# A change to a kernel

A Trainium2 kernel in Tile. Each change is traced through the code before it is run; then its result is given, and at the end why.

## The inputs

From the reference program:

~~~python
D_MODEL = 1024
BATCH = 1
SEQ = 1024
DEPTH = 1
HEAD_DIM = 64
N_HEADS_NA = 8
N_HEADS_DIL = 8
N_HEADS = N_HEADS_NA + N_HEADS_DIL
D_NA = N_HEADS_NA * HEAD_DIM
D_DIL = N_HEADS_DIL * HEAD_DIM
D_MIX = D_NA + D_DIL
D_FF = 2816
GRID_W = 64
NA_KH = 8
NA_KW = 16
NA_COL_BLOCK = 16
NA_COL_SPAN = 32
DIL_PATTERNS = ((128, 1), (512, 4), (2048, 16))
DIL_QBLOCK = 128
T5_BUCKETS = 32
T5_MAX_DIST = 1024
NORM_EPS = 1e-6
MASK_VALUE = -1e30
kernel_name = 'hybrid_na_dilated_macaron_layer'
_drawn_inputs = setup_inputs
def setup_inputs(seed: int = 0) -> dict:
    key = jax.random.key(seed)
    ks = jax.random.split(key, 20)
    def nrm(k, shape, scale):
        return jax.random.normal(k, shape, jnp.float32) * scale
    def gain(k, shape):
        return 1.0 + 0.05 * jax.random.normal(k, shape, jnp.float32)
    return {
        'x': nrm(ks[0], (BATCH, SEQ, D_MODEL), 1.0),
        'ffn1_pre_g': gain(ks[1], (DEPTH, D_MODEL)),
        'ffn1_w_gate': nrm(ks[2], (DEPTH, D_MODEL, D_FF), D_MODEL ** -0.5),
        'ffn1_w_up': nrm(ks[3], (DEPTH, D_MODEL, D_FF), D_MODEL ** -0.5),
        'ffn1_w_down': nrm(ks[4], (DEPTH, D_FF, D_MODEL), D_FF ** -0.5),
        'ffn1_post_g': gain(ks[5], (DEPTH, D_MODEL)),
        'mix_pre_g': gain(ks[6], (DEPTH, D_MODEL)),
        'w_qkv': nrm(ks[7], (DEPTH, D_MODEL, 3 * D_MIX), D_MODEL ** -0.5),
        'na_rel_bias': nrm(ks[8], (DEPTH, N_HEADS_NA, 2 * NA_KH - 1, 2 * NA_KW - 1), 0.5),
        't5_rel_bias': nrm(ks[9], (N_HEADS_DIL, T5_BUCKETS), 0.5),
        'na_out_g': gain(ks[10], (DEPTH, D_NA)),
        'dil_out_g': gain(ks[11], (DEPTH, D_DIL)),
        'w_out': nrm(ks[12], (DEPTH, D_MIX, D_MODEL), D_MIX ** -0.5),
        'mix_post_g': gain(ks[13], (DEPTH, D_MODEL)),
        'ffn2_pre_g': gain(ks[14], (DEPTH, D_MODEL)),
        'ffn2_w_gate': nrm(ks[15], (DEPTH, D_MODEL, D_FF), D_MODEL ** -0.5),
        'ffn2_w_up': nrm(ks[16], (DEPTH, D_MODEL, D_FF), D_MODEL ** -0.5),
        'ffn2_w_down': nrm(ks[17], (DEPTH, D_FF, D_MODEL), D_FF ** -0.5),
        'ffn2_post_g': gain(ks[18], (DEPTH, D_MODEL)),
    }
def setup_inputs(seed=0):
    import zlib
    import numpy as np
    out = dict(_drawn_inputs(seed))
    spreads = {}
    factors = {'ffn2_post_g': 3.675}
    for name, (base, spread) in spreads.items():
        noise = np.random.default_rng([zlib.crc32(name.encode()), seed]).standard_normal(out[name].shape)
        drawn = base * np.exp(spread * noise) if base else spread * noise
        out[name] = jnp.asarray(drawn.astype(out[name].dtype))
    for name, factor in factors.items():
        out[name] = (out[name] * factor).astype(out[name].dtype)
    return out
~~~

## The kernel

This version passes the check below. Parts that the changes do not touch are left out, as marked.

~~~python
from collections import deque
from contextlib import ExitStack
import numpy as np
import concourse.bass as bass
import concourse.tile as tile
from concourse import mybir
from concourse.masks import make_identity
F32 = mybir.dt.float32
F32R = mybir.dt.float32r
I32 = mybir.dt.int32
AF = mybir.ActivationFunctionType
ALU = mybir.AluOpType
PSUM = bass.MemoryType.PSUM
SEQ, D, DFF = 1024, 1024, 2816
P, T = 128, 512
KD = D // P
PARTS = ((0, 12), (12, 22))
EPS = 1e-6
NEG = -1e30
NP = 4
RW = 132
QK_ORDER = (4, 5, 6, 7, 0, 1, 2, 3)
class Ctx:
    def __init__(self, tc):
        self.tc, self.nc = tc, tc.nc
        self.todo = deque()
        self.late = deque()
    def tick(self, n=1):
        for _ in range(min(n, len(self.todo))):
            self.todo.popleft()()
    def flush(self):
        self.tick(len(self.todo))
    def after(self, task, depth=2):
        self.late.append(task)
        while len(self.late) > depth:
            self.late.popleft()()
class Weights:
    AHEAD = 2
    def __init__(self, c, srcs):
        self.c, self.srcs, self.ready = c, deque(srcs), deque()
    def fetch(self):
        c, nc = self.c, self.c.nc
        raw = c.wp.tile([P, 1024], F32, tag="raw", name="wraw")
        nc.sync.dma_start(raw, self.srcs.popleft())
        hi = c.wp.tile([P, 1024], F32R, tag="hi", name="whi")
        nc.scalar.copy(hi, raw)
        lo = c.wp.tile([P, 1024], F32R, tag="lo", name="wlo")
        nc.vector.tensor_sub(lo, raw, hi.bitcast(F32))
        self.ready.append((hi, lo))
    def next(self):
        while self.srcs and len(self.ready) <= self.AHEAD:
            self.fetch()
        return self.ready.popleft()
def down_srcs(wd):
    for _ in range(2):
        for f0, f1 in PARTS:
            yield from nat_srcs(wd, f0 // 2, f1 // 2)
def nat_srcs(w, i0, i1):
    for g in range(2):
        for i in range(i0, i1):
            yield w[g, i]
def qkv_srcs(wqk, wv):
    for _ in range(2):
        yield from nat_srcs(wv, 0, KD // 2)
        for p in QK_ORDER:
            yield wqk[p]
            yield wqk[8 + p]
def rstd_of(c, ss, n, scale):
    nc = c.nc
    v, y, e = [c.small.tile([P, 1], F32, tag=t, name=t) for t in ("v", "y", "e")]
    if ss.shape[1] == 2:
        nc.vector.tensor_add(v, ss[:, 0:1], ss[:, 1:2])
        ss = v
    nc.vector.tensor_scalar(v, ss, 1.0 / n, EPS, op0=ALU.mult, op1=ALU.add)
    nc.vector.tensor_scalar(y.bitcast(I32), v.bitcast(I32), 1, None, op0=ALU.logical_shift_right)
    nc.vector.tensor_scalar(y.bitcast(I32), y.bitcast(I32), -1.0, float(0x5F3759DF), op0=ALU.mult, op1=ALU.add)
    for i in range(3):
        nc.vector.scalar_tensor_tensor(e, y, v, y, op0=ALU.mult, op1=ALU.mult)
        s = scale if i == 2 else 1.0
        nc.vector.tensor_scalar(e, e, -0.5 * s, 1.5 * s, op0=ALU.mult, op1=ALU.add)
        nc.vector.tensor_mul(y, y, e)
    return y
def sumsq(c, x, ss):
    junk = c.xp.tile([P, D], F32, tag="xn", name="junk")
    c.nc.scalar.activation(junk[:, :x.shape[-1]], x, AF.Square, accum_out=ss)
def transpose_in(c, x, hi, lo, tag="tr", pool=None):
    nc = c.nc
    ps = (pool or c.pst).tile([P, 4, P], F32, tag=tag, name="trp")
    for j in range(4):
        nc.tensor.transpose(ps[:, j, :], x[:, j * P:(j + 1) * P], c.ident)
    nc.scalar.copy(hi, ps)
    nc.vector.tensor_sub(lo, ps, hi.bitcast(F32))
def prep_tile(c, x, t, gain, xhi, xlo):
    ss = c.small.tile([P, 1], F32, tag="ss", name="ss")
    sumsq(c, x, ss)
    r = rstd_of(c, ss, D, 1.0)
    xn = c.xp.tile([P, D], F32, tag="xn", name="xn")
    c.nc.vector.scalar_tensor_tensor(xn, x, r, gain, op0=ALU.mult, op1=ALU.mult)
    cols = slice(t * P, (t + 1) * P)
    for q in range(2):
        k = slice(4 * q, 4 * q + 4)
        transpose_in(c, xn[:, q * T:(q + 1) * T], xhi[:, k, cols], xlo[:, k, cols])
def load_gain(c, g):
    t = c.xp.tile([P, D], F32, tag="gain", name="gain")
    c.nc.gpsimd.dma_start(t, g.broadcast_to([P, D]))
    return t
def mm3(c, out, ahi, alo, bhi, blo, start, stop, resumed=False):
    mm = c.nc.tensor.matmul
    mm(out, ahi, bhi, start=start, stop=False, skip_group_check=resumed)
    mm(out, ahi, blo, start=False, stop=False, skip_group_check=resumed)
    mm(out, alo, bhi, start=False, stop=stop, skip_group_check=resumed)
def gemm_t(c, xhi, xlo):
    hi, lo = c.w.next()
    ps = c.psm.tile([P, T], F32, tag="mm", name="mmp")
    for k in range(KD):
        sl = slice(k * P, (k + 1) * P)
        mm3(c, ps, hi[:, sl], lo[:, sl], xhi[:, k, :], xlo[:, k, :], k == 0, k == KD - 1)
    return ps
def gemm_nat(c, lhs, sink):
    n = len(lhs)
    for dmh in range(2):
        acc = [c.psm.tile([P, T], F32, tag="mm", name="accp") for _ in range(4)]
        def mms(t, k, w):
            (ghi, glo), (hi, lo) = lhs[k], w
            sl, ws = slice(t * P, (t + 1) * P), slice(k % 2 * T, k % 2 * T + T)
            mm3(c, acc[t], ghi[:, sl], glo[:, sl], hi[:, ws], lo[:, ws], k == 0, k == n - 1)
        for i in range(n // 2 - 2):
            w = c.w.next()
            for k in (2 * i, 2 * i + 1):
                for t in range(4):
                    mms(t, k, w)
            c.tick()
        last = [(k, w) for k0 in (n - 4, n - 2) for w in [c.w.next()] for k in (k0, k0 + 1)]
        for t in range(4):
            for k, w in last:
                mms(t, k, w)
            sink(t, dmh, acc[t])
            if t % 2:
                c.tick()
class Products:
    ORDER = ("B11", "B21", "B22", "T1", "T3", "T2", "T4")
    def __init__(self, c, xa, xb):
        self.c, self.xa, self.xb, self.ops = c, xa, xb, {}
    def operand(self, name, xs, col):
        c, nc = self.c, self.c.nc
        op = (self.xa if name in self.ORDER[:2] else self.xb).tile([P, 4, 2, T], F32R, tag="k", name="xo")
        self.ops[name] = [op[:, k] for k in range(4)]
        for k in range(4):
            o = op[:, k]
            ps = c.pst.tile([P, 4, P], F32, tag="tr", name="trp")
            for t in range(4):
                nc.tensor.transpose(ps[:, t, :], xs[:, t, col + k * P:col + (k + 1) * P], c.ident)
            ps = ps.rearrange("p a b -> p (a b)")
            nc.scalar.copy(o[:, 0], ps)
            nc.vector.tensor_sub(o[:, 1], ps, o[:, 0].bitcast(F32))
    def first(self, a):
        self.operand("B11", a, 0)
        self.operand("B21", a, T)
    def rest(self, a, b):
        nc = self.c.nc
        a1, a2, b1, b2 = a[:, :, :T], a[:, :, T:], b[:, :, :T], b[:, :, T:]
        self.operand("B22", b, T)
        nc.vector.tensor_sub(a1, b1, a1)
        self.operand("T1", a, 0)
        nc.gpsimd.tensor_sub(b1, b2, b1)
        nc.vector.tensor_sub(b2, b2, a1)
        self.operand("T2", b, T)
        nc.vector.tensor_sub(a2, a2, b2)
        self.operand("T3", b, 0)
        self.operand("T4", a, T)
    def weights(self, src):
        c, nc = self.c, self.c.nc
        r = []
        for f in range(2):
            t = c.gw.tile([P, 2, T], F32, tag="raw", name="graw", bufs=4)
            nc.sync.dma_start(t.rearrange("p a b -> p (a b)"), src[f])
            r.append(t)
        (a11, a12), (a21, a22) = [(t[:, 0], t[:, 1]) for t in r]
        def split(x):
            o = c.gw.tile([P, 2, T], F32R, tag="op", name="wop", bufs=8)
            nc.scalar.copy(o[:, 0], x)
            nc.vector.tensor_sub(o[:, 1], x, o[:, 0].bitcast(F32))
            return o
        yield split(a11)
        yield split(a12)
        s = [c.gw.tile([P, 2, T], F32, tag="s", name="s", bufs=2) for _ in range(2)]
        s1, s2, s3, s4 = s[0][:, 0], s[0][:, 1], s[1][:, 0], s[1][:, 1]
        nc.gpsimd.tensor_add(s1, a21, a22)
        nc.gpsimd.tensor_sub(s2, s1, a11)
        yield split(s2)
        nc.gpsimd.tensor_sub(s3, a11, a21)
        yield split(s3)
        yield split(s1)
        nc.vector.tensor_sub(s4, a12, s2)
        yield split(s4)
        yield split(a22)
    def product(self, w, name, bank, start):
        for k, x in enumerate(self.ops[name]):
            sl = slice(k * P, (k + 1) * P)
            mm3(self.c, bank, w[:, 0, sl], w[:, 1, sl], x[:, 0], x[:, 1], start and k == 0, k == 3, not start)
    def matrix(self, src, tmp, out):
        c, nc = self.c, self.c.nc
        ws = self.weights(src)
        a, b, d = tmp
        def bank():
            return c.psm.tile([P, T], F32, tag="mm", name="mmp")
        x = bank()
        self.product(next(ws), "B11", x, True)
        nc.scalar.copy(a, x)
        yield
        y = bank()
        self.product(next(ws), "B21", y, True)
        out(0, 0, y, a)
        yield
        self.product(next(ws), "T2", x, False)
        nc.scalar.copy(b, x)
        yield
        z = bank()
        self.product(next(ws), "T3", z, True)
        yield
        self.product(next(ws), "T1", x, False)
        nc.scalar.copy(d, x)
        out(1, 1, z, d)
        yield
        self.product(next(ws), "B22", x, False)
        out(0, 1, x, None)
        yield
        self.product(next(ws), "T4", z, False)
        out(1, 0, z, b)
        yield
def gate_up(c, pr, wg, wu, gd):
    nc = c.nc
    def matrices():
        for p in range(DFF // (2 * P)):
            t = c.kp.tile([P, 8, T], F32, tag="k", name="g")
            g = [t[:, 2 * i:2 * i + 2] for i in range(2)]
            tmp = [t[:, i] for i in range(4, 8)]
            def gate(i, j, ps, sb, g=g):
                if sb is None:
                    nc.scalar.activation(g[i][:, j], ps, AF.Silu)
                    return
                nc.vector.tensor_add(g[i][:, j], ps, sb)
                nc.scalar.activation(g[i][:, j], g[i][:, j], AF.Silu)
            def up(i, j, ps, sb, g=g, p=p):
                if sb is not None:
                    nc.vector.tensor_add(sb, ps, sb)
                    nc.gpsimd.tensor_mul(g[i][:, j], g[i][:, j], sb)
                else:
                    nc.vector.tensor_mul(g[i][:, j], g[i][:, j], ps)
                if (i, j) in ((0, 1), (1, 0)):
                    nc.sync.dma_start(gd[2 * p + i], g[i])
            yield pr.matrix(wg[p], tmp[0:3], gate)
            yield pr.matrix(wu[p], (tmp[3], tmp[0], tmp[2]), up)
    prev = None
    for m in matrices():
        next(m)
        if prev:
            next(prev)
        next(m)
        if prev:
            next(prev)
        for _ in range(3):
            next(m)
        prev = m
    next(prev)
    next(prev)
def down_half(c, h, gd, gain, finish):
    nc = c.nc
    hs = c.kp.tile([P, 4, D], F32, tag="k", name="hs")
    ss = [c.small.tile([P, 2], F32, tag=f"fss{t}", name="fss") for t in range(4)]
    for pi, (f0, f1) in enumerate(PARTS):
        g = []
        for f in range(f0, f1):
            if (f - f0) % 4 == 0:
                g4 = c.kp.tile([P, 4, 2, T], F32R, tag="k", name="g4")
            raw = c.gr.tile([P, T], F32, tag="gr", name="gr")
            nc.gpsimd.dma_start(raw, gd[f][:, h])
            ghl = g4[:, (f - f0) % 4]
            nc.scalar.copy(ghl[:, 0], raw)
            nc.vector.tensor_sub(ghl[:, 1], raw, ghl[:, 0].bitcast(F32))
            g.append((ghl[:, 0], ghl[:, 1]))
        def sink(t, dmh, ps):
            o = hs[:, t, dmh * T:(dmh + 1) * T]
            if pi == 0:
                nc.scalar.copy(o, ps)
            else:
                nc.vector.tensor_add(o, ps, o)
                sumsq(c, o, ss[t][:, dmh:dmh + 1])
                nc.gpsimd.tensor_mul(o, o, gain[:, dmh * T:(dmh + 1) * T])
        gemm_nat(c, g, sink)
    for t in range(4):
        finish(t, hs[:, t, :], ss[t])
def bias_consts():
    d = np.arange(-255, 256)
    def bucket(rel):
        n = np.abs(rel)
        large = 8 + (np.log(np.maximum(n, 1) / 8.0) / np.log(128.0) * 8).astype(np.int64)
        large = np.minimum(large, 15)
        return np.where(rel > 0, 16, 0) + np.where(n < 8, n, large)
    onehot = np.zeros((32, 1022), np.float32)
    onehot[bucket(d), np.arange(511)] = 1.0
    onehot[bucket(4 * d), 511 + np.arange(511)] = 1.0
    lncount = np.empty((1, 1022), np.float32)
    lncount[0, :511] = np.where(np.abs(d) <= 64, 0.0, NEG)
    cnt = (np.abs(d) <= 64).astype(np.int64) + (d % 4 == 0)
    lncount[0, 511:] = np.where(cnt > 0, np.log(np.maximum(cnt, 1)), NEG)
    c = np.arange(P) % 8
    e = np.arange(8)
    m = np.zeros((P, 16, 3, 8), np.float32)
    m[:, :, 0] = np.where(e[None] >= c[:, None], 0.0, NEG)[:, None]
    m[:, :, 2] = np.where(e[None] < c[:, None], 0.0, NEG)[:, None]
    return onehot, lncount, m.reshape(P, 384)
def build_bias(c, rel, t5, onehot, lncount):
    nc = c.nc
    stk = c.dr.tile([8, 8, 15, 24], F32, name="stk")
    t5t = c.small.tile([32, 8], F32, tag="t5", name="t5t", bufs=1)
    nc.gpsimd.dma_start(t5t, t5.rearrange("h b -> b h"))
    for i in range(2):
        oh = c.xp.tile([P, D], F32, tag="xn", name="oh")
        cols = slice(511 * i, 511 * i + 511)
        nc.gpsimd.dma_start(oh[:32, :511], onehot[:, cols])
        lc = c.xp.tile([P, D], F32, tag="xn", name="lc")
        nc.gpsimd.dma_start(lc[:8, :511], lncount[:, cols].broadcast_to([8, 511]))
        ps = c.pst.tile([P, 4, P], F32, tag="tr", name="tabp").rearrange("p a b -> p (a b)")
        nc.tensor.matmul(ps[:8, :511], t5t, oh[:32, :511], start=True, stop=True)
        nc.vector.tensor_add(lc[:8, :511], ps[:8, :511], lc[:8, :511])
        g = c.gab[i]
        dst = bass.AP(tensor=g.tensor, offset=g.offset, ap=[[P * 640, 8], [641, P], [1, 511]])
        nc.gpsimd.dma_start(dst, lc[:8, :511].unsqueeze(1).broadcast_to([8, P, 511]))
    neg = c.xp.tile([P, D], F32, tag="xn", name="neg")
    nc.gpsimd.memset(neg[:, :384], NEG)
    nc.gpsimd.dma_start(c.nb.rearrange("h p r e -> p h (r e)"), neg[:, :384].unsqueeze(1).broadcast_to([P, 8, 384]))
    for cc in range(8):
        nc.gpsimd.dma_start(stk[cc], rel[:, :, 7 - cc:31 - cc])
    for r in range(16):
        r0 = min(max(r - 4, 0), 8)
        nc.gpsimd.dma_start(c.nb[:, r * 8:r * 8 + 8, r0:r0 + 8, :].rearrange("h c r e -> c h (r e)"),
                            stk[:, :, r0 - r + 7:r0 - r + 15, :].rearrange("c h r e -> c h (r e)"))
def qkv_half(c, h, xhi, xlo):
    nc = c.nc
    def sink(t, g, ps):
        vt = c.ev.tile([P, T], F32, tag="vt", name="vt")
        nc.scalar.copy(vt, ps)
        nc.gpsimd.dma_start(c.v[g][h * T + t * P:h * T + (t + 1) * P, :], vt)
    gemm_nat(c, [(xhi[:, k, :], xlo[:, k, :]) for k in range(KD)], sink)
    for p in QK_ORDER:
        for kind in range(2):
            ps = gemm_t(c, xhi, xlo)
            e = c.ev.tile([P, 2, T], F32R, tag="qk", name="qk")
            strip = kind == 0 and p < NP
            if kind == 0:
                sc = c.ev.tile([P, T], F32, tag="qs", name="qs")
                if strip:
                    nc.scalar.activation(sc.rearrange("p (s r c) -> p r s c", r=8, s=8),
                                         ps.rearrange("p (r s c) -> p r s c", r=8, s=8), AF.Copy, scale=0.125)
                else:
                    nc.scalar.activation(sc, ps, AF.Copy, scale=0.125)
            else:
                sc = ps
            nc.scalar.copy(e[:, 0], sc)
            nc.vector.tensor_sub(e[:, 1], sc, e[:, 0].bitcast(F32))
            d = c.qk[p][kind]
            for j in range(2):
                if strip:
                    dst = d[j].rearrange("p (s r c) -> p s (r c)", s=8, r=16)[:, :, h * 64:h * 64 + 64]
                    nc.gpsimd.dma_start(dst, e[:, j].bitcast(F32).rearrange("p (s x) -> p s x", s=8))
                else:
                    nc.gpsimd.dma_start(d[j, :, h * T:(h + 1) * T], e[:, j].bitcast(F32))
            c.tick()
def load_stack(c, p, hd):
    nc = c.nc
    st = c.kp.tile([P, 3, SEQ], F32R, tag="k", name="st")
    rows = slice(hd * 64, hd * 64 + 64)
    q, k = c.qk[p]
    for u in range(2):
        dst = slice(u * 64, u * 64 + 64)
        nc.gpsimd.dma_start(st[dst, 0, :], q[u, rows, :])
        nc.gpsimd.dma_start(st[dst, 1:3, :], k[:, rows, :].rearrange("j p n -> p j n"))
    return st
def softmax_rows(c, ps, bias, s, ex, pout, neg, den):
    c.nc.vector.tensor_tensor_reduce(out=s, in0=ps, in1=bias, scale=-1.0, scalar=3e38,
                                     op0=ALU.add, op1=ALU.min, accum_out=neg)
    c.nc.scalar.activation(pout, ex, AF.Exp, bias=neg, scale=-1.0, accum_out=den)
def transpose_blocks(c, src, n, eng):
    nc = c.nc
    ps = c.pspt.tile([P, 4, P], F32, tag="pt", name="ptp")
    for j in range(n):
        nc.tensor.transpose(ps[:, j, :], src[:, j * P:(j + 1) * P], c.ident)
    pt = c.ptp.tile([P, 4, P], F32, tag="pt", name="pt")
    (nc.scalar.copy if eng else nc.vector.tensor_copy)(pt[:, :n], ps[:, :n])
    return pt
class DilPair:
    def __init__(self, c, p, og):
        self.c, self.p, self.pi, self.og = c, p, p - NP, og
        nc, pi = c.nc, self.pi
        self.va = c.op.tile([P, 11, P], F32, tag="va", name="va")
        self.vb = c.vp.tile([P, 4, 2, P], F32, tag="vb", name="vb")
        v = c.v[1][:, pi * P:(pi + 1) * P]
        nc.sync.dma_start(self.va[:, 0:7], v[64:960, :].rearrange("(u p) f -> p u f", p=P))
        nc.sync.dma_start(self.va[:, 7:9], v[0:256, :].rearrange("(u p) f -> p u f", p=P))
        nc.sync.dma_start(self.va[:, 9:11], v[768:1024, :].rearrange("(u p) f -> p u f", p=P))
        for ci in range(4):
            nc.sync.dma_start(self.vb[:, ci], v.rearrange("(j i c) f -> c i j f", j=2, c=4)[ci])
    def outputs(self):
        c = self.c
        self.oa = c.op.tile([P, 8, P], F32, tag="oa", name="oa")
        self.sa = c.op.tile([P, 8, 4], F32, tag="sa", name="sa")
        self.ob = c.op.tile([P, 8, RW], F32, tag="ob", name="ob")
    def bias(self, hd):
        c, nc = self.c, self.c.nc
        g = c.gp.tile([P, 2, 384], F32, tag="g", name="g")
        for i in range(2):
            nc.sync.dma_start(g[:, i], c.gab[i][2 * self.pi + hd, :, 127:511])
        return g
    def head(self, hd, st, g):
        for part in (1, 0):
            for quad in range(2):
                self.quad(hd, st, g, part, quad)
    def quad(self, hd, st, g, part, quad):
        c, nc = self.c, self.c.nc
        po = []
        for un in range(2):
            ps = c.pss.tile([P, 2, 256], F32, tag="s", name="sp")
            s = c.pp.tile([P, 2, 256], F32, tag="s", name="s")
# ... lines 425 to 446 left out
    def outs(self, hd, part, quad, un, s, po):
        c, nc = self.c, self.c.nc
        if un == 0:
            po.append(c.pso.tile([P, 4, P], F32, tag="o", name="po"))
# ... lines 451 to 468 left out
    def regroup(self):
        c, nc = self.c, self.c.nc
        d = c.ob[self.pi]
        for ci in range(4):
            nc.sync.dma_start(d.rearrange("(j i c) w -> c i j w", j=2, c=4)[ci], self.ob[:, 2 * ci:2 * ci + 2, :])
        self.obn = c.op.tile([P, 8, RW], F32, tag="obn", name="obn")
        nc.sync.dma_start(self.obn, d.rearrange("(b p) w -> p b w", p=P))
        c.todo.append(lambda: None)
        c.todo.append(self.merge)
    def merge(self):
        c, nc, sa, obn = self.c, self.c.nc, self.sa, self.obn
        w = c.op.tile([P, 2, 8, 2], F32, tag="w", name="w")
        mn = c.op.tile([P, 8, 2], F32, tag="mn", name="mn")
# ... lines 482 to 486 left out
        dn = c.op.tile([P, 2, 8, 2], F32, tag="dn", name="dn")
# ... lines 488 to 493 left out
        def bc(i):
            return w[:, i].unsqueeze(3).broadcast_to([P, 8, 2, 64])
        def hv(a):
            return a.rearrange("p b (h f) -> p b h f", h=2)
# ... lines 498 to 501 left out
def na_v(c, p):
    vs = c.vp.tile([P, 8, P], F32, tag="vb", name="vs")
    src = c.v[0][:, p * P:(p + 1) * P].rearrange("(r s c) f -> r c s f", r=16, s=8)
    for r in range(16):
        c.nc.sync.dma_start(vs[r * 8:r * 8 + 8], src[r])
    return vs
def na_bias(c, p, hd):
    nb = c.gp.tile([P, 2, 384], F32, tag="g", name="nb")
    c.nc.sync.dma_start(nb[:, 0], c.nb[2 * p + hd].rearrange("p r e -> p (r e)"))
    c.nc.gpsimd.tensor_add(nb[:, 1], nb[:, 0], c.cmask)
    return nb
def na_head(c, p, hd, og, vs, st, nb, done):
    nc = c.nc
    kv = [st[:, 1 + i].rearrange("p (r w) -> p r w", r=16) for i in range(2)]
    for s in range(8):
        if s % 4 == 0:
            stt = c.at.tile([P, 2, 4], F32, tag="st", name="stt", bufs=3)
# ... lines 519 to 523 left out
        ps = c.pss.tile([P, 512], F32, tag="s", name="sp")
# ... lines 525 to 529 left out
        sb = c.pp.tile([P, 384], F32, tag="s", name="sb")
        pb = c.pp.tile([P, 384], F32, tag="pb", name="pb")
# ... lines 532 to 535 left out
        def outs(s=s, u=u, k0=k0, n=n, pb=pb, stt=stt, po=po):
            if u == 0:
                po.append(c.pso.tile([P, 4, P], F32, tag="o", name="po"))
# ... lines 539 to 543 left out
            rd = c.at.tile([P, 4], F32, tag="rd", name="rd", bufs=3)
# ... lines 545 to 551 left out
def group_norm_tile(c, og, b, gain, k0, strip, ot):
    nc = c.nc
    o = og[:, b, :]
    ss = c.small.tile([P, 1], F32, tag="ss", name="ss")
    junk = c.at.tile([P, 512], F32, tag="junk", name="junk")
    nc.scalar.activation(junk, o, AF.Square, accum_out=ss)
    r = rstd_of(c, ss, 512, 1.0)
    nc.vector.scalar_tensor_tensor(o, o, r, gain, op0=ALU.mult, op1=ALU.mult)
# ... lines 560 to 564 left out
    ps = c.pspt.tile([P, 4, P], F32, tag="pt", name="trp")
# ... lines 566 to 568 left out
        src = ps[:, :, hf * 64:hf * 64 + 64].rearrange("p k (r c) -> p k r c", r=8)
# ... lines 570 to 572 left out
def layer(tc, a, out):
    nc = tc.nc
    c = Ctx(tc)
    with ExitStack() as ctx:
        def pool(name, bufs, stack=ctx, **kw):
            return stack.enter_context(tc.tile_pool(name=name, bufs=bufs, **kw))
        def sub():
            return ctx.enter_context(ExitStack())
        def gemm_psum(stack):
            c.psm = pool("psm", 6, stack, space=PSUM, reuse_waits="tile")
            c.pst = pool("pst", 2, stack, space=PSUM, reuse_waits="tile")
        c.dr = pool("dr", 1, space=bass.MemoryType.DRAM)
        c.base = pool("base", 1)
        c.small = pool("small", 4)
        c.kp = pool("kp", 4)
        c.ident = c.base.tile([P, P], F32, name="ident")
        make_identity(nc, c.ident)
        c.gab = [c.dr.tile([8, P, 640], F32, name=f"gab{i}") for i in range(2)]
        c.nb = c.dr.tile([8, P, 16, 24], F32, name="nb")
        c.qk = [[c.dr.tile([2, P, SEQ], F32, name=f"qk{p}_{k}") for k in range(2)] for p in range(8)]
        c.v = [c.dr.tile([SEQ, 512], F32, name=f"v{g}") for g in range(2)]
        c.ob = [c.dr.tile([SEQ, RW], F32, name=f"ob{g}") for g in range(4)]
        gd = [[c.dr.tile([P, 2, T], F32, name=f"g{i}_{f}") for f in range(DFF // P)] for i in range(2)]
        x1 = [c.dr.tile([P, D], F32, name=f"x1_{t}") for t in range(8)]
        x2 = [c.dr.tile([P, D], F32, name=f"x2_{t}") for t in range(8)]
        x0 = [a["x"][t * P:(t + 1) * P, :] for t in range(8)]
        o = [out[t * P:(t + 1) * P, :] for t in range(8)]
        def srcs():
            yield from down_srcs(a["wd1"])
            yield from qkv_srcs(a["wqk"], a["wv"])
            for _ in range(2):
                yield from nat_srcs(a["wo"], 0, KD // 2)
        def k16():
            return c.kp.tile([P, 4, D], F32, tag="k", name="xn")
        def new_xt():
            return (c.xt.tile([P, KD, T], F32R, tag="xhi", name="xhi"),
                    c.xt.tile([P, KD, T], F32R, tag="xlo", name="xlo"))
        def finisher(h, src, dst, half, emit, later):
            def finish(t, hg, ss):
                def task():
                    x = c.xp.tile([P, D], F32, tag="x", name="x")
                    nc.gpsimd.dma_start(x, src[h * 4 + t])
                    r = rstd_of(c, ss, D, half)
                    nc.vector.scalar_tensor_tensor(x, hg, r, x, op0=ALU.mult, op1=ALU.add)
                    nc.gpsimd.dma_start(dst[h * 4 + t], x)
                    if emit is not None:
                        emit(t, x)
                if later:
                    c.todo.append(task)
                else:
                    task()
            return finish
        def normed(xn, x, gain):
            ss = c.small.tile([P, 1], F32, tag="ss", name="ss")
            if xn is x:
                junk = c.gw.tile([P, 2, T], F32, tag="s", name="junk", bufs=2).rearrange("p a b -> p (a b)")
            else:
                junk = xn
            nc.scalar.activation(junk, x, AF.Square, accum_out=ss)
            r = rstd_of(c, ss, D, 1.0)
            nc.vector.scalar_tensor_tensor(xn, x, r, gain, op0=ALU.mult, op1=ALU.mult)
        s2 = sub()
        with ExitStack() as s:
            gemm_psum(s)
            c.gw = pool("gw", 1, s, side="right")
            xb = pool("xb", 5, s)
            g1 = c.gw.tile([P, D], F32, tag="gain", name="gain")
            nc.gpsimd.dma_start(g1, a["ffn1_pre_g"].broadcast_to([P, D]))
            pr = Products(c, c.kp, xb)
            xs = []
            for h in range(2):
                xs.append(k16())
                for t in range(4):
                    x = xs[h][:, t, :]
                    (nc.sync if t % 2 else nc.scalar).dma_start(x, x0[h * 4 + t])
                    normed(x, x, g1)
                if h == 0:
                    pr.first(xs[0])
            pr.rest(*xs)
            gate_up(c, pr, a["wg1"], a["wu1"], gd[0])
        s1 = sub()
        gemm_psum(s1)
        c.wp = pool("wp", 3, s2, side="right", reuse_waits="tile")
        c.w = Weights(c, srcs())
        c.xp = pool("xp", 2, s1, side="right", reuse_waits="tile")
        c.xt = pool("xt", 2, s1, reuse_waits="tile")
        p1, g2 = load_gain(c, a["ffn1_post_g"]), load_gain(c, a["mix_pre_g"])
        c.todo.append(lambda: build_bias(c, a["na_rel_bias"], a["t5_rel_bias"], a["onehot"], a["lncount"]))
        mt = []
        with tc.tile_pool(name="gr", bufs=2, side="right", reuse_waits="tile") as c.gr:
            for h in range(2):
                mt.append(new_xt())
                down_half(c, h, gd[0], p1, finisher(h, x0, x1, 0.5, lambda t, x, h=h: prep_tile(c, x, t, g2, *mt[h]), True))
        with tc.tile_pool(name="ev", bufs=2, reuse_waits="tile") as c.ev:
            qkv_half(c, 0, *mt[0])
            c.flush()
            qkv_half(c, 1, *mt[1])
        s1.close()
        s3, s4 = sub(), sub()
        og = [c.kp.tile([P, 8, 512], F32, tag="k", name="og") for g in range(2)]
        for n, b in (("vp", 2), ("gp", 2), ("at", 1), ("pp", 4), ("ptp", 4)):
            setattr(c, n, pool(n, b, s4, side="right", reuse_waits="tile"))
        for n, b in (("pss", 3), ("pspt", 3), ("pso", 2)):
            setattr(c, n, pool(n, b, s4, space=PSUM, reuse_waits="tile"))
        def group_gain(name):
            t = c.at.tile([P, 512], F32, tag="gn", name="gn")
            nc.sync.dma_start(t, a[name].broadcast_to([P, 512]))
            return t
        c.cmask = c.at.tile([P, 384], F32, tag="cmask", name="cmask", bufs=1)
        nc.sync.dma_start(c.cmask, a["cmask"])
        heads = [(p, hd) for p in QK_ORDER for hd in range(2)]
        pairs, loaded = {}, deque()
        def load_head():
            if not heads:
                return
            p, hd = heads.pop(0)
            st = load_stack(c, p, hd)
            if hd == 0:
                pairs[p] = DilPair(c, p, og[1]) if p >= NP else na_v(c, p)
            loaded.append((pairs[p], st, pairs[p].bias(hd) if p >= NP else na_bias(c, p, hd)))
        def next_head():
            load_head()
            return loaded.popleft()
        with tc.tile_pool(name="op", bufs=2, reuse_waits="tile") as c.op:
            load_head()
            for p in range(NP, 2 * NP):
                for hd in range(2):
                    d, st, g = next_head()
                    if hd == 0:
                        d.outputs()
                    d.head(hd, st, g)
            vs, st, nb = next_head()
            na_head(c, 0, 0, og[0], vs, st, nb, lambda q: None)
            while c.late:
                c.late.popleft()()
            c.flush()
        s5 = sub()
        c.xt = pool("xt2", 2, s5, reuse_waits="tile")
        ot = [new_xt() for _ in range(2)]
        gn = [None, group_gain("dil_out_g")]
        for b in range(8):
            c.todo.append(lambda b=b: group_norm_tile(c, og[1], b, gn[1], 4, False, ot))
        def last(quad):
            c.flush()
            if gn[0] is None:
                gn[0] = group_gain("na_out_g")
            for b in range(4 * quad, 4 * quad + 4):
                c.todo.append(lambda b=b: group_norm_tile(c, og[0], b, gn[0], 0, True, ot))
        for p in range(NP):
            for hd in range(2):
                if p or hd:
                    vs, st, nb = next_head()
                    na_head(c, p, hd, og[0], vs, st, nb, last if (p, hd) == (NP - 1, 1) else lambda q: None)
        while c.late:
            c.late.popleft()()
        c.flush()
        s4.close()
        s6 = sub()
        gemm_psum(s6)
        c.xp = pool("xp2", 2, s5, reuse_waits="tile")
        p2, g3 = load_gain(c, a["mix_post_g"]), load_gain(c, a["ffn2_pre_g"])
        xs = []
        for h in range(2):
            xs.append(k16())
            hs, ss = [None] * 4, [c.small.tile([P, 2], F32, tag=f"fss{t}", name="fss") for t in range(4)]
            def sink(t, dmh, ps):
                if dmh == 0:
                    hs[t] = c.xp.tile([P, D], F32, tag="hs", name="hs", bufs=4)
                cols = slice(dmh * T, (dmh + 1) * T)
                sumsq(c, ps, ss[t][:, dmh:dmh + 1])
                nc.vector.tensor_mul(hs[t][:, cols], ps, p2[:, cols])
            gemm_nat(c, [(ot[h][0][:, k, :], ot[h][1][:, k, :]) for k in (4, 5, 6, 7, 0, 1, 2, 3)], sink)
            finish = finisher(h, x1, x2, 1.0, lambda t, x, h=h: normed(xs[h][:, t, :], x, g3), True)
            for t in range(4):
                finish(t, hs[t], ss[t])
            if h == 0:
                pr = Products(c, c.kp, None)
                c.todo.append(lambda: pr.first(xs[0]))
        c.flush()
        s6.close()
        s5.close()
        s2.close()
        with ExitStack() as s:
            gemm_psum(s)
            c.gw = pool("gw2", 1, s, side="right", reuse_waits="tile")
            pr.xb = pool("xb2", 5, s, reuse_waits="tile")
            pr.rest(*xs)
            gate_up(c, pr, a["wg2"], a["wu2"], gd[1])
        gemm_psum(ctx)
        c.wp = pool("wp2", 3, side="right", reuse_waits="tile")
        c.w = Weights(c, down_srcs(a["wd2"]))
        c.xp = pool("xp3", 2, side="right", reuse_waits="tile")
        c.gr = pool("gr2", 2, side="right", reuse_waits="tile")
        p3 = load_gain(c, a["ffn2_post_g"])
        for h in range(2):
            down_half(c, h, gd[1], p3, finisher(h, x2, o, 0.5, None, h == 0))
def _cols(w):
    return np.ascontiguousarray(w.reshape(-1, P, w.shape[1] // P, P).transpose(2, 1, 0, 3).reshape(-1, P, w.shape[0]))
def _rows(w):
    return np.ascontiguousarray(w.reshape(-1, 2, P, 2, T).transpose(3, 0, 2, 1, 4).reshape(2, -1, P, 2 * T))
def kernel(**inputs):
# ... lines 774 to 777 left out
    for f in ("1", "2"):
        arrays[f"wg{f}"] = _cols(x[f"ffn{f}_w_gate"][0]).reshape(-1, 2, P, D)
        arrays[f"wu{f}"] = _cols(x[f"ffn{f}_w_up"][0]).reshape(-1, 2, P, D)
        arrays[f"wd{f}"] = _rows(x[f"ffn{f}_w_down"][0])
    arrays["wqk"] = _cols(x["w_qkv"][0][:, :2 * D])
    arrays["wv"] = _rows(x["w_qkv"][0][:, 2 * D:])
    wo = x["w_out"][0]
    arrays["wo"] = _rows(np.concatenate([wo[D // 2:], wo[:D // 2]]))
    for n in ("ffn1_pre_g", "ffn1_post_g", "mix_pre_g", "na_out_g", "dil_out_g", "mix_post_g",
              "ffn2_pre_g", "ffn2_post_g"):
        arrays[n] = x[n]
    arrays["na_rel_bias"] = x["na_rel_bias"][0]
# ... lines 790 to 793 left out
    for n, v in arrays.items():
        feed[f"in_{n}_dram"] = np.ascontiguousarray(v)
        args[n] = nc.dram_tensor(f"in_{n}_dram", v.shape, mybir.dt.from_np(v.dtype), kind="ExternalInput").ap()
    out = nc.dram_tensor("out_0_dram", (SEQ, D), F32, kind="ExternalOutput").ap()
# ... lines 798 to 802 left out
~~~

## The check

Each version is built for the chip and then run in the instruction-level simulator with its race detector on. The run must end, and the outputs must be finite and agree with the reference within bounds. A version can fail by a data race, a semaphore race, a deadlock, NaN or inf, wrong values, a read of memory that it has not written, or a refusal by the build. The simulator fills memory that was never written with NaN and refuses most reads of bytes that still belong to an earlier tile. Tile gives a tile its slot at its first write; tiles of one tag take their slots in the order in which the code first writes them, while other ready work may be reordered; a deadlock over slots is found when the kernel is built.

## Change 1, to the kernel above

~~~diff
--- before.py
+++ after.py
@@ -67,15 +67,17 @@
             yield wqk[8 + p]
 def rstd_of(c, ss, n, scale):
     nc = c.nc
-    v, y, e = [c.small.tile([P, 1], F32, tag=t, name=t) for t in ("v", "y", "e")]
-    if ss.shape[1] == 2:
-        nc.vector.tensor_add(v, ss[:, 0:1], ss[:, 1:2])
-        ss = v
+    w = ss.shape[1]
+    v, y, e = [c.small.tile([P, 4], F32, tag=t, name=t)[:, :w] for t in ("v", "y", "e")]
     nc.vector.tensor_scalar(v, ss, 1.0 / n, EPS, op0=ALU.mult, op1=ALU.add)
     nc.vector.tensor_scalar(y.bitcast(I32), v.bitcast(I32), 1, None, op0=ALU.logical_shift_right)
     nc.vector.tensor_scalar(y.bitcast(I32), y.bitcast(I32), -1.0, float(0x5F3759DF), op0=ALU.mult, op1=ALU.add)
     for i in range(3):
-        nc.vector.scalar_tensor_tensor(e, y, v, y, op0=ALU.mult, op1=ALU.mult)
+        if w == 1:
+            nc.vector.scalar_tensor_tensor(e, y, v, y, op0=ALU.mult, op1=ALU.mult)
+        else:
+            nc.vector.tensor_mul(e, y, y)
+            nc.vector.tensor_mul(e, e, v)
         s = scale if i == 2 else 1.0
         nc.vector.tensor_scalar(e, e, -0.5 * s, 1.5 * s, op0=ALU.mult, op1=ALU.add)
         nc.vector.tensor_mul(y, y, e)
@@ -90,19 +92,24 @@
         nc.tensor.transpose(ps[:, j, :], x[:, j * P:(j + 1) * P], c.ident)
     nc.scalar.copy(hi, ps)
     nc.vector.tensor_sub(lo, ps, hi.bitcast(F32))
-def prep_tile(c, x, t, gain, xhi, xlo):
-    ss = c.small.tile([P, 1], F32, tag="ss", name="ss")
-    sumsq(c, x, ss)
+def norm_pair(c, xs, outs, gain, junks=None):
+    ss = c.small.tile([P, 2], F32, tag="ss", name="ss")
+    for i in range(2):
+        c.nc.scalar.activation((junks or outs)[i], xs[i], AF.Square, accum_out=ss[:, i:i + 1])
     r = rstd_of(c, ss, D, 1.0)
-    xn = c.xp.tile([P, D], F32, tag="xn", name="xn")
-    c.nc.vector.scalar_tensor_tensor(xn, x, r, gain, op0=ALU.mult, op1=ALU.mult)
-    cols = slice(t * P, (t + 1) * P)
-    for q in range(2):
-        k = slice(4 * q, 4 * q + 4)
-        transpose_in(c, xn[:, q * T:(q + 1) * T], xhi[:, k, cols], xlo[:, k, cols])
+    for i in range(2):
+        c.nc.vector.scalar_tensor_tensor(outs[i], xs[i], r[:, i:i + 1], gain, op0=ALU.mult, op1=ALU.mult)
+def prep_pair(c, xs, t, gain, xhi, xlo):
+    xn = [c.xp.tile([P, D], F32, tag="xn", name="xn") for _ in range(2)]
+    norm_pair(c, xs, xn, gain)
+    for i in range(2):
+        cols = slice((t + i) * P, (t + i + 1) * P)
+        for q in range(2):
+            k = slice(4 * q, 4 * q + 4)
+            transpose_in(c, xn[i][:, q * T:(q + 1) * T], xhi[:, k, cols], xlo[:, k, cols])
 def load_gain(c, g):
     t = c.xp.tile([P, D], F32, tag="gain", name="gain")
-    c.nc.gpsimd.dma_start(t, g.broadcast_to([P, D]))
+    c.nc.sync.dma_start(t, g.broadcast_to([P, D]))
     return t
 def mm3(c, out, ahi, alo, bhi, blo, start, stop, resumed=False):
     mm = c.nc.tensor.matmul
@@ -228,7 +235,7 @@
         self.product(next(ws), "T4", z, False)
         out(1, 0, z, b)
         yield
-def gate_up(c, pr, wg, wu, gd):
+def gate_up(c, pr, wg, wu, gd, rest):
     nc = c.nc
     def matrices():
         for p in range(DFF // (2 * P)):
@@ -251,12 +258,21 @@
                     nc.sync.dma_start(gd[2 * p + i], g[i])
             yield pr.matrix(wg[p], tmp[0:3], gate)
             yield pr.matrix(wu[p], (tmp[3], tmp[0], tmp[2]), up)
+    ms = matrices()
+    early = [next(ms), next(ms)]
+    for m in early:
+        next(m)
+        next(m)
+    rest()
     prev = None
-    for m in matrices():
-        next(m)
+    for m in early + list(ms):
+        started = m in early
+        if not started:
+            next(m)
         if prev:
             next(prev)
-        next(m)
+        if not started:
+            next(m)
         if prev:
             next(prev)
         for _ in range(3):
@@ -264,10 +280,10 @@
         prev = m
     next(prev)
     next(prev)
-def down_half(c, h, gd, gain, finish):
+def down_half(c, h, gd, gains, finish):
     nc = c.nc
     hs = c.kp.tile([P, 4, D], F32, tag="k", name="hs")
-    ss = [c.small.tile([P, 2], F32, tag=f"fss{t}", name="fss") for t in range(4)]
+    ss = c.small.tile([P, 2, 4], F32, tag="fss", name="fss")
     for pi, (f0, f1) in enumerate(PARTS):
         g = []
         for f in range(f0, f1):
@@ -285,11 +301,11 @@
                 nc.scalar.copy(o, ps)
             else:
                 nc.vector.tensor_add(o, ps, o)
-                sumsq(c, o, ss[t][:, dmh:dmh + 1])
-                nc.gpsimd.tensor_mul(o, o, gain[:, dmh * T:(dmh + 1) * T])
+                sumsq(c, o, ss[:, dmh, t:t + 1])
+                nc.gpsimd.tensor_mul(o, o, gains[0][:, dmh * T:(dmh + 1) * T])
         gemm_nat(c, g, sink)
-    for t in range(4):
-        finish(t, hs[:, t, :], ss[t])
+    for t in (0, 2):
+        finish(t, [hs[:, t + i, :] for i in range(2)], ss[:, :, t:t + 2])
 def bias_consts():
     d = np.arange(-255, 256)
     def bucket(rel):
@@ -336,7 +352,7 @@
         r0 = min(max(r - 4, 0), 8)
         nc.gpsimd.dma_start(c.nb[:, r * 8:r * 8 + 8, r0:r0 + 8, :].rearrange("h c r e -> c h (r e)"),
                             stk[:, :, r0 - r + 7:r0 - r + 15, :].rearrange("c h r e -> c h (r e)"))
-def qkv_half(c, h, xhi, xlo):
+def qkv_half(c, h, xhi, xlo, ready=None):
     nc = c.nc
     def sink(t, g, ps):
         vt = c.ev.tile([P, T], F32, tag="vt", name="vt")
@@ -367,6 +383,8 @@
                 else:
                     nc.gpsimd.dma_start(d[j, :, h * T:(h + 1) * T], e[:, j].bitcast(F32))
             c.tick()
+        if ready and p == QK_ORDER[2]:
+            ready()
 def load_stack(c, p, hd):
     nc = c.nc
     st = c.kp.tile([P, 3, SEQ], F32R, tag="k", name="st")
@@ -607,66 +625,73 @@
         def new_xt():
             return (c.xt.tile([P, KD, T], F32R, tag="xhi", name="xhi"),
                     c.xt.tile([P, KD, T], F32R, tag="xlo", name="xlo"))
-        def finisher(h, src, dst, half, emit, later):
+        def finisher(h, src, dst, half, emit, later, eng=nc.gpsimd):
             def finish(t, hg, ss):
                 def task():
-                    x = c.xp.tile([P, D], F32, tag="x", name="x")
-                    nc.gpsimd.dma_start(x, src[h * 4 + t])
-                    r = rstd_of(c, ss, D, half)
-                    nc.vector.scalar_tensor_tensor(x, hg, r, x, op0=ALU.mult, op1=ALU.add)
-                    nc.gpsimd.dma_start(dst[h * 4 + t], x)
+                    xs = []
+                    for i in range(2):
+                        xs.append(c.xp.tile([P, D], F32, tag="x", name="x"))
+                        nc.gpsimd.dma_start(xs[i], src[h * 4 + t + i])
+                    s = c.small.tile([P, 2], F32, tag="s2", name="s2")
+                    nc.vector.tensor_add(s, ss[:, 0], ss[:, 1])
+                    r = rstd_of(c, s, D, half)
+                    for i in range(2):
+                        nc.vector.scalar_tensor_tensor(xs[i], hg[i], r[:, i:i + 1], xs[i], op0=ALU.mult, op1=ALU.add)
+                        eng.dma_start(dst[h * 4 + t + i], xs[i])
                     if emit is not None:
-                        emit(t, x)
+                        emit(t, xs)
                 if later:
                     c.todo.append(task)
                 else:
                     task()
             return finish
-        def normed(xn, x, gain):
-            ss = c.small.tile([P, 1], F32, tag="ss", name="ss")
-            if xn is x:
-                junk = c.gw.tile([P, 2, T], F32, tag="s", name="junk", bufs=2).rearrange("p a b -> p (a b)")
-            else:
-                junk = xn
-            nc.scalar.activation(junk, x, AF.Square, accum_out=ss)
-            r = rstd_of(c, ss, D, 1.0)
-            nc.vector.scalar_tensor_tensor(xn, x, r, gain, op0=ALU.mult, op1=ALU.mult)
         s2 = sub()
         with ExitStack() as s:
             gemm_psum(s)
             c.gw = pool("gw", 1, s, side="right")
             xb = pool("xb", 5, s)
             g1 = c.gw.tile([P, D], F32, tag="gain", name="gain")
-            nc.gpsimd.dma_start(g1, a["ffn1_pre_g"].broadcast_to([P, D]))
             pr = Products(c, c.kp, xb)
             xs = []
-            for h in range(2):
+            def normed(h):
                 xs.append(k16())
                 for t in range(4):
-                    x = xs[h][:, t, :]
-                    (nc.sync if t % 2 else nc.scalar).dma_start(x, x0[h * 4 + t])
-                    normed(x, x, g1)
-                if h == 0:
-                    pr.first(xs[0])
-            pr.rest(*xs)
-            gate_up(c, pr, a["wg1"], a["wu1"], gd[0])
+                    (nc.sync if t % 2 else nc.scalar).dma_start(xs[h][:, t, :], x0[h * 4 + t])
+                    if h + t == 0:
+                        nc.sync.dma_start(g1, a["ffn1_pre_g"].broadcast_to([P, D]))
+                for t in (0, 2):
+                    x = [xs[h][:, t + i, :] for i in range(2)]
+                    junk = [c.gw.tile([P, D], F32, tag="s", name="junk", bufs=2) for _ in range(2)]
+                    norm_pair(c, x, x, g1, junk)
+            def rest():
+                normed(1)
+                pr.rest(*xs)
+            normed(0)
+            pr.first(xs[0])
+            gate_up(c, pr, a["wg1"], a["wu1"], gd[0], rest)
         s1 = sub()
         gemm_psum(s1)
         c.wp = pool("wp", 3, s2, side="right", reuse_waits="tile")
         c.w = Weights(c, srcs())
         c.xp = pool("xp", 2, s1, side="right", reuse_waits="tile")
         c.xt = pool("xt", 2, s1, reuse_waits="tile")
-        p1, g2 = load_gain(c, a["ffn1_post_g"]), load_gain(c, a["mix_pre_g"])
+        gains = []
+        c.todo.append(lambda: gains.extend(load_gain(c, a[n]) for n in ("ffn1_post_g", "mix_pre_g")))
         c.todo.append(lambda: build_bias(c, a["na_rel_bias"], a["t5_rel_bias"], a["onehot"], a["lncount"]))
         mt = []
         with tc.tile_pool(name="gr", bufs=2, side="right", reuse_waits="tile") as c.gr:
             for h in range(2):
                 mt.append(new_xt())
-                down_half(c, h, gd[0], p1, finisher(h, x0, x1, 0.5, lambda t, x, h=h: prep_tile(c, x, t, g2, *mt[h]), True))
+                down_half(c, h, gd[0], gains, finisher(
+                    h, x0, x1, 0.5, lambda t, x, h=h: prep_pair(c, x, t, gains[1], *mt[h]), True))
         with tc.tile_pool(name="ev", bufs=2, reuse_waits="tile") as c.ev:
             qkv_half(c, 0, *mt[0])
             c.flush()
-            qkv_half(c, 1, *mt[1])
+            stacks = {}
+            def ready():
+                for hd in range(2):
+                    stacks[NP, hd] = load_stack(c, NP, hd)
+            qkv_half(c, 1, *mt[1], ready)
         s1.close()
         s3, s4 = sub(), sub()
         og = [c.kp.tile([P, 8, 512], F32, tag="k", name="og") for g in range(2)]
@@ -686,7 +711,7 @@
             if not heads:
                 return
             p, hd = heads.pop(0)
-            st = load_stack(c, p, hd)
+            st = stacks.get((p, hd)) or load_stack(c, p, hd)
             if hd == 0:
                 pairs[p] = DilPair(c, p, og[1]) if p >= NP else na_v(c, p)
             loaded.append((pairs[p], st, pairs[p].bias(hd) if p >= NP else na_bias(c, p, hd)))
@@ -734,38 +759,39 @@
         xs = []
         for h in range(2):
             xs.append(k16())
-            hs, ss = [None] * 4, [c.small.tile([P, 2], F32, tag=f"fss{t}", name="fss") for t in range(4)]
+            hs, ss = [None] * 4, c.small.tile([P, 2, 4], F32, tag="fss", name="fss")
             def sink(t, dmh, ps):
                 if dmh == 0:
                     hs[t] = c.xp.tile([P, D], F32, tag="hs", name="hs", bufs=4)
                 cols = slice(dmh * T, (dmh + 1) * T)
-                sumsq(c, ps, ss[t][:, dmh:dmh + 1])
+                sumsq(c, ps, ss[:, dmh, t:t + 1])
                 nc.vector.tensor_mul(hs[t][:, cols], ps, p2[:, cols])
             gemm_nat(c, [(ot[h][0][:, k, :], ot[h][1][:, k, :]) for k in (4, 5, 6, 7, 0, 1, 2, 3)], sink)
-            finish = finisher(h, x1, x2, 1.0, lambda t, x, h=h: normed(xs[h][:, t, :], x, g3), True)
-            for t in range(4):
-                finish(t, hs[t], ss[t])
+            finish = finisher(h, x1, x2, 1.0, lambda t, x, h=h: norm_pair(
+                c, x, [xs[h][:, t + i, :] for i in range(2)], g3), True)
+            for t in (0, 2):
+                finish(t, hs[t:t + 2], ss[:, :, t:t + 2])
             if h == 0:
                 pr = Products(c, c.kp, None)
                 c.todo.append(lambda: pr.first(xs[0]))
+        s6.close()
         c.flush()
-        s6.close()
         s5.close()
         s2.close()
         with ExitStack() as s:
             gemm_psum(s)
             c.gw = pool("gw2", 1, s, side="right", reuse_waits="tile")
             pr.xb = pool("xb2", 5, s, reuse_waits="tile")
-            pr.rest(*xs)
-            gate_up(c, pr, a["wg2"], a["wu2"], gd[1])
+            gate_up(c, pr, a["wg2"], a["wu2"], gd[1], lambda: pr.rest(*xs))
         gemm_psum(ctx)
         c.wp = pool("wp2", 3, side="right", reuse_waits="tile")
         c.w = Weights(c, down_srcs(a["wd2"]))
-        c.xp = pool("xp3", 2, side="right", reuse_waits="tile")
-        c.gr = pool("gr2", 2, side="right", reuse_waits="tile")
-        p3 = load_gain(c, a["ffn2_post_g"])
+        c.gr = pool("gr2", 4, side="right", reuse_waits="tile")
+        c.xp = pool("xp3", 4, side="right", reuse_waits="tile")
+        gains = []
+        c.todo.append(lambda: gains.append(load_gain(c, a["ffn2_post_g"])))
         for h in range(2):
-            down_half(c, h, gd[1], p3, finisher(h, x2, o, 0.5, None, h == 0))
+            down_half(c, h, gd[1], gains, finisher(h, x2, o, 0.5, None, h == 0, nc.gpsimd if h == 0 else nc.sync))
 def _cols(w):
     return np.ascontiguousarray(w.reshape(-1, P, w.shape[1] // P, P).transpose(2, 1, 0, 3).reshape(-1, P, w.shape[0]))
 def _rows(w):
~~~

### Trace

1. Hunks in order.
   - `rstd_of`: tags `v`, `y`, `e` become `[P, 4]` sliced to width `w`; for `w > 1` two `tensor_mul` replace one instruction.
   - `prep_tile` becomes `norm_pair` and `prep_pair`, using two `xn` tiles; `load_gain` moves to the sync queue.
   - `gate_up`: new `rest` argument; two matrices are started (two products each) before `rest()`. Tags `k`, `mm`, `raw`, `op`, `s`, `tr`.
   - `down_half`: `gains` list, one `fss` tile `[P, 2, 4]`, pairs of rows.
   - `qkv_half`: `ready` callback after `p == QK_ORDER[2]`, which loads two `st` tiles of tag `k`.
   - `finisher`: two `x` tiles per task, new tag `s2`, choice of store queue.
   - First phase: `normed(h)` per half; `normed(1)` and `pr.rest` move into `rest`, behind the early products.
   - Gains loaded from `c.todo`; `stacks` consulted in `load_head`.
   - Output projection: pairs; `s6.close()` before `c.flush()`.
   - Second FFN: `pr.rest` is passed as the callback.
   - Tail: `gr2` and `xp3` get 4 buffers; gain loaded lazily.

2. `rstd_of` with `w = 2`: `tensor_mul(e, y, y)` then `tensor_mul(e, e, v)` gives y²v, as the fused form did. All operands are SBUF `[P, 2]` slices. The removed two-column add reappears as `nc.vector.tensor_add(s, ss[:, 0], ss[:, 1])`, with `ss` sliced `[:, :, t:t + 2]`; the sink writes `ss[:, dmh, t:t + 1]`, so index 0 or 1 is the half and the sum is right.

3. `norm_pair` writes `ss[:, 0:1]` and `ss[:, 1:2]` before `rstd_of` reads them, and `r[:, i:i + 1]` is a `[P, 1]` scalar. With `junks=None` the squares land in `outs` and are then overwritten by the scaled values; `outs` differs from `xs` in both such calls. In the first phase `outs` is `xs`, but `junk` is given. Values hold.

4. `prep_pair` holds two `xn` tiles out of 2 buffers. `sumsq` also uses tag `xn`, but each task runs whole between sinks, so both `xn` tiles are written and transposed before another is requested. The `x` tag likewise needs two of two. No cycle there.

5. Lazy gains: the first tick falls in `gemm_nat` with n = 12, where `n // 2 - 2` is 4, so the first queued task runs during part 0 of half 0. `gains[0]` is first indexed at `pi == 1`, and `gains[1]` only in a later task. The name `gains` is rebound after every earlier task has been flushed. Closed by `c.flush()` after `qkv_half(c, 0, ...)`.

6. Early start in the first phase: how many slots of tag `k` are needed at once? `c.kp = pool("kp", 4)` gives four slots of 16 KiB. First writes in code order:
   - `normed(0)`: `xs[0]` through the x0 DMAs. Slot 1.
   - `pr.first(xs[0])`: `operand("B11", ...)` picks `self.xa`, which is `c.kp`, since `name in self.ORDER[:2]`. Slot 2.
   - `operand("B21", ...)`. Slot 3.
   - `gate_up`: `early = [next(ms), next(ms)]` makes `t = c.kp.tile([P, 8, T], F32, tag="k", name="g")` for p = 0; both matrices share it. The first `next(m)` issues `nc.scalar.copy(a, x)` with `a = tmp[0] = t[:, 4]`, the first write of `g`. Slot 4.
   - `rest()`: `normed(1)` does `xs.append(k16())`, also tag `k`, first written by the DMA from `x0[4]`. This is a fifth tile.

7. Can one of the four slots be released before that DMA? Take them in turn.
   - `xs[0]`: `pr.rest(*xs)` reads it in `nc.vector.tensor_sub(a1, b1, a1)`, where `b1` is a view of `xs[1]`, then in `operand("T1", a, 0)` and `operand("T4", a, T)`. Its last reads depend on `xs[1]`.
   - B11 and B21: `product(next(ws), "B11", x, True)` is run for all 22 matrices (DFF/(2P) = 11 pairs), so both live to the end of `gate_up`.
   - `g` for p = 0: it is last read by `nc.sync.dma_start(gd[2 * p + i], g[i])`, after the `T1`, `B22` and `T4` products. Those operands are made in `rest` from `xs[1]`.
   
   Each of the four waits, directly, through data or through other slots, for `xs[1]`, and `xs[1]` waits for one of the four.

8. Does reordering escape it? Were `xs[1]` written before `g`, `rest` could finish, `xs[0]` and `xs[1]` would free two slots, and `g` would follow; the earlier code had exactly that order (xs[0], B11, B21, xs[1], then g). But tiles of one tag are first written in code order, and the changed code writes `g` first. The write of `g` has everything it needs: B11 is ready, the weights come from `gw`, and psm has 6 banks against four requested (two per early matrix). So `g` takes slot 4 and `xs[1]` can never start. The `gw` pools do not matter here: `op` has 8 buffers and only two splits are taken per matrix. This is a slot cycle, found when the kernel is built.

9. Could the generators postpone the write of `g`? `matrix` runs `nc.scalar.copy(a, x)` before its first `yield`, and `out(0, 0, y, a)` before its second; each early `m` receives two `next` calls. The writes are issued before `rest()`. The cycle stands.

10. Second FFN, same question: `xs[0]`, `xs[1]`, B11 and B21 fill the four slots before `gate_up`, and `g` is the fifth. Here, of SBUF, `rest` writes only `xb2` tiles and existing `xs` tiles, so it can be ready work passing the blocked copy, and the `xs` releases would then serve `g`. That place does not by itself force a cycle.

11. `ready` at p = 6 in half 1: `qk[4]` had both halves written at the first entry of `QK_ORDER`, so `load_stack(c, NP, hd)` reads completed rows, with Tile tracking the DRAM tile. The two `st` tiles plus two `og` tiles make four, as before. `stacks.get(...) or load_stack` depends on a tile's truth value, which the printed lines do not settle.

12. `s6.close()` before the flush: half 1's `gemm_nat` (n = 8) gives 4 ticks per `dmh`, 8 in all, against 3 tasks queued by half 0, so `pr.first`, the only PSUM user, has run. The two remaining tasks use only SBUF.

13. Space, first phase, in bytes: kp 65536, xb 81920, gw 4096×(4 + 8 + 2 + 1) = 61440, ident 512. The sum is 209408. The small pool with 32-byte rows is 6 tags×4×32 + 32 = 800, giving 210208 against about 208 KiB. Tail: kp 64, wp2 36, xp3 48 and gr2 8 KiB, 156 in all. Both fit.

14. Weighing: values, space and the other reorderings hold as far as the printed lines show. The fifth `k` tile in the first FFN is certain on every schedule that keeps the first-write order of a tag, and it is met at build time, before any value exists. The forecast is a deadlock over the `kp` slots: `xs[1]` waits on `xs[0]`, B11, B21 or `g`, all of which wait on `xs[1]`.

Verdict before the run: it deadlocks (chance of passing: 5 in 100).

### Result

The version deadlocked.

~~~text
DeadlockException: Deadlock detected!
Tile graw_721 (needed by I-722, InstDMACopy from kernel.py::183) is waiting for a slot of tag 'raw' of pool 'gw' (bufs=4); all of that tag's slots are held by graw_285, graw_287, graw_324, graw_326.
Tile xn_362 (needed by I-364, InstDMACopy from kernel.py::659) is waiting for a slot of tag 'k' of pool 'kp' (bufs=4); all of that tag's slots are held by g_283, xn_169, xo_225, xo_254.
If the tiles on a line above must be live at the same time, raise bufs= for their tag or give some of them another tag.
  line 824, in kernel: with tile.TileContext(nc) as tc:
~~~

## Trying a fix

Steps 6 to 8 found this: in `kp`, `xn_362` is `xs[1]`, and holders `g_283`, `xn_169`, `xo_225`, `xo_254` are `g`, `xs[0]`, B11, B21. `graw_721` is downstream. `xs[1]` needs a slot outside `kp`; `xb` supplies one, since T4 can inherit it after T3.

~~~diff
--- before.py
+++ after.py
@@ -655,5 +655,5 @@
             xs = []
             def normed(h):
-                xs.append(k16())
+                xs.append((c.kp, xb)[h].tile([P, 4, D], F32, tag="k", name="xn"))
                 for t in range(4):
                     (nc.sync if t % 2 else nc.scalar).dma_start(xs[h][:, t, :], x0[h * 4 + t])
~~~

`kp` then holds `xs[0]`, B11, B21 and `g`, while `xb` holds `xs[1]`, B22, T1, T2 and T3. T4 is the sixth `xb` tile; the last reads of `xs[1]` are the T3 transposes, so its slot comes free without T4. Both tile shapes take 16 KiB, so the space total stays. The second FFN needs `rest` to pass the blocked copy, and the truth value of a stacked tile stays open; both are modest risks. Chance of passing: 82 in 100.

The patched version passed the check.

The run confirms that the build orders every instruction and that the outputs agree in the simulator; the patched version was not run on a chip. The patch cures the fault. The early products stay ahead of the `x0` loads of half 1, and no buffer count changes. What it gives up is that T4 can be written only once T3's transposes have read `xs[1]`. A sixth `xb` buffer would lift that wait, but 16384 bytes do not fit in the about 2,600 left. Putting the first `g` in `xb` instead would close another cycle: it would hold the fifth slot beside B22, T1, T2 and T3, so T4 would have none, and `g` is last used after the T4 product.

## Why change 1 failed

The deciding rule is stated with the check: tiles of one tag are first written in the order in which the code writes them. A slot also comes free only after the last use of its tile. Before the change, `normed` for both halves and `pr.rest` stood ahead of `gate_up`, so `xs[1]` had its slot before `g` asked for one, and `g` could wait for the slots of `xs` without holding anything up.

On a chip. The build stops while the instructions are being ordered, so no program exists and nothing reaches a chip.

The trace in hindsight. Steps 6 to 9 decided it, and they hold. Step 8 set `gw` aside by counting only `op`; the message also shows `raw` stuck, two tiles for each of two early matrices against `bufs=4`. With no change to `raw` the patched version passes, so that line followed from the `kp` cycle.

The patched version keeps `stacks.get((p, hd)) or load_stack(c, p, hd)` and `s6.close()` before `c.flush()`. Its pass shows that neither fails the check, which leaves the doubt of step 11 without effect there and agrees with step 12. Step 10's view of the second FFN is borne out as well: there `g` is still the fifth tile of tag `k`, first written before `rest`, and the build finds no deadlock.

To carry over. When a change starts work before the tiles it finally depends on are loaded, list the first writes of each tag in the new code order, and check whether any holder of a full tag can be released without the tile that waits.
